# A change to a kernel

A Trainium2 kernel in raw Bass. Each change is traced through the code before it is run; then its result is given, and at the end why.

## The inputs

From the reference program:

~~~python
D_MODEL = 2048
BATCH = 1
SEQ = 256
DEPTH = 2
HEAD_DIM = 128
N_HEADS = D_MODEL // HEAD_DIM
A_Q_HEADS = N_HEADS // 2
A_KV_HEADS = A_Q_HEADS // 4
A_HALF_WINDOW = 128
B_HEADS = N_HEADS - A_Q_HEADS
B_CONFIGS = ((128, 1), (512, 4), (2048, 16))
C_HEADS = N_HEADS
GRID_W = 64
NA_KH = 8
NA_KW = 16
RMS_EPS = 1e-5
NEG = -1e30
A_Q_COLS = A_Q_HEADS * HEAD_DIM
A_KV_COLS = A_KV_HEADS * HEAD_DIM
B_COLS = B_HEADS * HEAD_DIM
AB_WIDTH = A_Q_COLS + B_COLS
AB_SPLITS = (A_Q_COLS,
             A_Q_COLS + A_KV_COLS,
             A_Q_COLS + 2 * A_KV_COLS,
             A_Q_COLS + 2 * A_KV_COLS + B_COLS,
             A_Q_COLS + 2 * A_KV_COLS + 2 * B_COLS,
             A_Q_COLS + 2 * A_KV_COLS + 3 * B_COLS)
AB_IN_COLS = A_Q_COLS + 2 * A_KV_COLS + 3 * B_COLS + AB_WIDTH
C_WIDTH = C_HEADS * HEAD_DIM
C_IN_COLS = 4 * C_WIDTH
DEPTH_2 = 1
POOL_WINDOWS = (2, 4, 8, 16)
POOL_GROUPS = 4
POOL_GROUP_DIM = D_MODEL // 16
GDN_HEAD_DIM = 128
GDN_CONV = 4
def setup_inputs(seed=0):
    out = dict(first_inputs(seed))
    for name, value in second_inputs(seed + 1).items():
        if name != "x":
            out[name + "_2"] = value
    return out
def setup_inputs(seed=0):
    import zlib
    import numpy as np
    out = dict(_drawn_inputs(seed))
    spreads = {}
    factors = {'ln_ab': 7.675,
     'sink_a': 4.877,
     'ln_c': 8.0,
     'rpb_c': 4.262,
     'norm1_w_2': 3.823,
     'pool_b_2': 64.0,
     'gdn_norm_w_2': 23.605,
     'lru_conv_b_2': 10.573,
     'lru_ba_2': 200.0,
     'lru_bx_2': 198.16,
     'norm2_w_2': 12.386,
     'final_norm_w_2': 22.687,
     'pool_scale_2': 7.782}
    for name, (base, spread) in spreads.items():
        noise = np.random.default_rng([zlib.crc32(name.encode()), seed]).standard_normal(out[name].shape)
        drawn = base * np.exp(spread * noise) if base else spread * noise
        out[name] = __import__('jax').numpy.asarray(drawn.astype(out[name].dtype))
    for name, factor in factors.items():
        out[name] = (out[name] * factor).astype(out[name].dtype)
    return out
~~~

## The kernel

This version passes the check below. Parts that the changes do not touch are left out, as marked.

~~~python
from contextlib import ExitStack
import concourse.bass as bass
from concourse import mybir
F32, FR = mybir.dt.float32, mybir.dt.float32r
ALU, ACT, AX_X = mybir.AluOpType, mybir.ActivationFunctionType, mybir.AxisListType.X
P = 128
S = 256
D = 2048
NT = S // P
NK = D // P
PANEL = 512
QK = 4
# ... lines 13 to 41 left out
AB_BY_TOKEN, C_BY_TOKEN = (0, 8), (2, 5, 8, 11)
# ... lines 43 to 59 left out
        self.eng, self.sem, self.n = eng, sem, 0
# ... lines 61 to 68 left out
def program(nc, a):
    ctx = ExitStack()
    with ctx:
        def sb(name, shape, dt=F32):
            return ctx.enter_context(nc.sbuf_tensor(name, shape, dt))
        def sem(name):
            return ctx.enter_context(nc.semaphore(name))
        resid = sb("resid", [P, NT, D])
        act_x = sb("act_x", [P, NK, 2, S], FR)
        act_hi, act_lo = act_x[:, :, 0, :], act_x[:, :, 1, :]
        raw = sb("raw", [P, 4, QK, PANEL])
        w_hi = sb("w_hi", [P, 2, QK, PANEL], FR)
        w_lo = sb("w_lo", [P, 2, QK, PANEL], FR)
# ... lines 82 to 89 left out
        scale_diag = sb("scale_diag", [P, NT, P])
        squared = sb("squared", [P, NT, PANEL])
        sb("apart", [P, APART])
        with nc.sbuf_tensor("proj", [P, 64, S], F32) as proj:
            pass
        ff_gate = sb("ff_gate", [P, NK, S])
        ff_x = sb("ff_x", [P, NK, 2, S], FR)
        ff_hi, ff_lo = ff_x[:, :, 0, :], ff_x[:, :, 1, :]
        acc = ctx.enter_context(nc.psum_tensor("acc", [P, 2, 2 * PANEL], F32))
        aux = ctx.enter_context(nc.psum_tensor("aux", [P, 4, PANEL], F32))
        rpb_rows = a["rpb_rows"]
        x_landed = [sem(f"x_landed{i}") for i in range(4)]
        xt_landed = [sem(f"xt_landed{i}") for i in range(4)]
        piece_landed = [sem(f"piece_landed{i}") for i in range(5)]
        x_begun_landed = sem("x_begun_landed")
# ... lines 105 to 111 stand in the diff
        var_ready, std_ready = sem("var_ready"), sem("std_ready")
        scale_diag_ready, scale_mm, scale_out = sem("scale_diag_ready"), sem("scale_mm"), sem("scale_out")
        turned, hi_act, lo_act = sem("turned"), sem("hi_act"), sem("lo_act")
        ones_ready = sem("ones_ready")
        params_turned, params_ready = sem("params_turned"), sem("params_ready")
        z_ready = sem("z_ready")
        v_turned, v_ready = sem("v_turned"), sem("v_ready")
        scores_ready, biased, neg_max, probs_exp = sem("scores_ready"), sem("biased"), sem("neg_max"), sem("probs_exp")
        probs_ready, probs_turned, probs_out = sem("probs_ready"), sem("probs_turned"), sem("probs_out")
        o_ready, o_out, gated, y_hi, y_lo = (sem(n) for n in ("o_ready", "o_out", "gated", "y_hi", "y_lo"))
        bias_landed = [sem(f"bias_landed{b}") for b in range(2)]
        rpb_landed = [sem(f"rpb_landed{b}") for b in range(2)]
        rpb_spread, bias_masked, mask_landed = sem("rpb_spread"), sem("bias_masked"), sem("mask_landed")
        lnf_landed, mid_landed = sem("lnf_landed"), sem("mid_landed")
        act_chain, dve_chain, pool_chain = sem("act_chain"), sem("dve_chain"), sem("pool_chain")
# ... lines 127 to 193 left out
        wide = lambda v: v.rearrange("p k n -> p (k n)").rearrange("p (k n) -> p k n", n=S)
# ... lines 195 to 251 left out
        def _(sp):
            def load(gp, dst, src, chunks=range(4)):
                for c in chunks:
                    sp.wait_ge(lo_ready, 4 * gp - 3 + c)
# ... lines 256 to 259 left out
            def load_up(gp, w, col):
                load(gp, lambda c: wide(raw[:, c]), up_piece(w, col))
# ... lines 262 to 295 left out
            for k in range(QK):
                load_first(0, k, 1, piece_landed[k] if k < QK - 1 else raw_landed[0])
# ... lines 298 to 302 left out
            load_first(3, 0, QK, raw_landed[3])
            sp.dma_start(ident[:], a["ident"]).then_inc(ident_landed, 16)
            first_up = lambda chunks: load(1, lambda c: wide(raw[:, c]), up_piece(a["w_in_ab"], AB_PANELS[1][0]), chunks)
# ... lines 306 to 316 left out
            for p, (col, _) in enumerate(AB_PANELS):
# ... lines 318 to 320 left out
                elif p > 1:
# ... lines 322 to 351 left out
                for half in range(2):
                    with sp.Fori(0, 4) as q:
                        load_up(gp + q + 4 * half, up, g * D + q * PANEL + half * FFN_GROUPS * D)
                with sp.Fori(0, 4) as q:
                    load_down(gp + q + 8, down, q * PANEL, g * D)
            for t in range(NT):
                for i, piece in enumerate(PIECES):
                    sp.wait_ge(out_ready, 2 * t + i + 1)
                    sp.dma_start(a["out"][t * P:(t + 1) * P, piece], resid[:, t, piece]).then_inc(stored, 16)
            sp.wait_ge(stored, 16 * 3 * NT)
        @block.scalar
        def _(act):
            chain = Chain(act, act_chain)
            copy = lambda out, in_, **k: nc.scalar.activation(out, in_, ACT.Copy, **k)
# ... lines 366 to 372 stand in the diff
                copy(out, halves(h ^ flip)[:, :, 1, :]).then_inc(low_copied, 1)
            def panel(gp, out, between=None, late=False, flip=0):
                for c in range(4):
                    if c % 2 == 1 and not (late and c == 1):
                        low_to(gp, c // 2, out(c // 2), flip)
                    if c < 2:
                        split(gp, c + 2)
                    else:
                        split(gp + 1, c - 2)
                    if late and c == 1:
                        if gp == AT_IN2:
                            act.wait_ge(resid_normed, 1)
                        low_to(gp, 0, out(0), flip)
                    if between:
                        between(c)
            def out_panel(gp, between=None, last=False, begun=False):
                for c in range(4):
                    if c < 2:
                        if not (begun and c == 0):
                            split(gp, c + 2)
                    elif not last:
                        split(gp + 1, c - 2)
# ... lines 395 to 420 left out
            def summed_squares(k, gp0, i):
                act.wait_ge(evacuated, 2 * (gp0 + i + 1))
# ... lines 423 to 425 left out
            def sum_into(k, gp0, gain=None, x_hi=None, also=None, last=False, begun=False):
                for i in range(N_OUT):
                    def between(c):
                        if c == 1 and i > 0:
                            summed_squares(k, gp0, i - 1)
                        if c == 2 and i > 0 and x_hi is not None:
                            high_of_x(k, i - 1, gain, x_hi)
                        if also:
                            also(i, c)
                    out_panel(gp0 + i, between, last=last and i == N_OUT - 1, begun=begun and i == 0)
                if x_hi is not None:
                    high_of_x(k, N_OUT - 1, gain, x_hi)
                summed_squares(k, gp0, N_OUT - 1)
                root(k)
            def high_of_x(k, i, gain, x_hi):
                act.wait_ge(turned, 4 * k + i - 3)
                for j in range(4):
                    kb = 4 * i + j
                    out, x = x_hi[:, kb, :], aux[:, 2 * (i % 2) + j // 2, (j % 2) * S:(j % 2 + 1) * S]
# ... lines 445 to 447 left out
                ins.then_inc(hi_act, 1)
# ... lines 449 to 485 left out
                def between(c):
                    if c % 2 == 0:
                        b = c // 2
                        if not (isinstance(n, int) and n + b == 0):
                            turn_out(layer, n + b - 1, 1 - b)
                        exps(layer, n + b, b)
# ... lines 492 to 495 left out
            def high(layer, j):
# ... lines 497 to 501 left out
            def finish(layer, gp):
                def between(c):
                    if c == 0:
                        turn_out(layer, HEADS - 1, 1)
                        act.wait_ge(evacuated, 2 * gp)
                        silu(0)
                    elif c == 1:
                        silu(1)
                        silu(2)
                        high(layer, 0)
                    else:
                        high(layer, c - 1)
                panel(gp, tile_pair(Z_TILE + 12), between)
                act.wait_ge(evacuated, 2 * (gp + 1))
                silu(3)
                split(gp + 1, 2)
                high(layer, 3)
            def mixers(p, c):
# ... lines 520 to 554 left out
                if (p, c) == (4, 2):
                    act.wait_ge(evacuated, 2 * (AT_IN2 + 4))
# ... lines 557 to 561 left out
                for n in (2, 3) if at == 22 else (at - 20,) if 20 <= at < 38 and at != 23 else ():
                    if c == 0:
                        act.wait_ge(evacuated, 2 * (AT_IN2 + p))
# ... lines 565 to 589 left out
            def middle():
# ... lines 591 to 620 left out
                act.wait_ge(evacuated, 2 * AT_OUT2)
# ... lines 622 to 628 left out
                split(AT_OUT2, 2)
# ... lines 630 to 638 left out
            def ffn():
                def gelu(g, i):
                    def between(c):
                        if c == 0:
                            act.wait_ge(ff_conv, 4 * g + i + 1)
                            gate = ff_gate[:, bass.ds(4 * i, 4), :]
                            nc.scalar.activation(gate, gate, ACT.Gelu_apprx_tanh).then_inc(ff_gelu, 1)
# ... lines 646 to 648 left out
                def val_panel(g, i):
                    gp = g * N_FFN + i + (AT_FFN + 4)
                    def out(h):
                        act.wait_ge(evacuated, 2 * gp + (h - 1))
                        return squared[:, h, :].rearrange("p (j s) -> p j s", j=2)
                    panel(gp, out, gelu(g, i))
                def group(g, last=False):
                    with act.Fori(0, 4) as i:
                        gate_panel(g, i)
                    with act.Fori(0, 4) as i:
                        val_panel(g, i)
                    gp = g * N_FFN + (AT_FFN + 8)
                    if last:
                        last_panels(gp)
                    else:
                        paired(act, 4, lambda i, parity: out_panel(gp + i))
                def last_panels(gp):
                    for i in range(N_OUT - 1):
                        out_panel(gp + i, lambda c: summed_squares(4, gp, i - 1) if c == 1 and i > 0 else None,
                                  last=i == N_OUT - 2)
                    gp = gp + N_OUT - 1
                    for c in range(2):
                        act.wait_ge(raw_landed[c], 16 * gp + 16)
# ... lines 672 to 678 stand in the diff
                        act.wait_ge(last_added, t + 1)
                        nc.scalar.activation(squared[:, t, :], resid[:, t, LAST], ACT.Square,
                                             accum_out=parts[:, t, N_OUT - 1:N_OUT]).then_inc(last_squares, 1)
                        act.wait_ge(last_var, 1)
                        act.wait_ge(last_squares, t + 1)
                        nc.scalar.activation(std[:, t:t + 1], parts[:, t, N_OUT - 1:N_OUT], ACT.Sqrt,
                                             bias=var[:, t:t + 1], scale=1.0 / D).then_inc(last_std, 1)
                        act.wait_ge(last_rstd, t + 1)
                        copy(resid[:, t, LEFT], x_f[:, t, LEFT], scale=rstd[:, t:t + 1]).then_inc(out_left, 1)
                        act.wait_ge(out_left, t + 1)
                        act.dma_start(a["out"][t * P:(t + 1) * P, LEFT], resid[:, t, LEFT]).then_inc(stored, 16)
                group(0)
                with act.Fori(1, FFN_GROUPS - 1) as g:
                    group(g)
                group(FFN_GROUPS - 1, last=True)
            act.dma_start(flat_proj[:, 48 * S - NK:49 * S], a["x_begun"]).then_inc(x_begun_landed, 16)
            act.dma_start(xt[:, 1:4, :], a["xt"][P:PANEL, :].rearrange("(k p) s -> p k s", p=P)).then_inc(xt_landed[0], 16)
            def first_high(i):
# ... lines 697 to 699 left out
                ins.then_inc(hi_act, 1)
# ... lines 701 to 703 left out
            act.wait_ge(ones_ready, 1)
            nc.scalar.activation(std, ones[:, 0:NT], ACT.Sqrt).then_inc(chain.sem, 1)
            chain.n += 1
            for k in range(QK):
                act.wait_ge(*((x_begun_landed, 16) if k == 0 else (xt_landed[0], 16)))
                copy(act_hi[:, k, :], xt[:, k, :], scale=first_gain[:, k:k + 1]
                     ).then_inc(begun_x_hi if k < QK - 1 else hi_act, 1)
                act.wait_ge(piece_landed[k] if k < QK - 1 else raw_landed[0], 16)
                copy(w_hi[:, 0, k], raw[:, 0, k]).then_inc(begun_hi if k < QK - 1 else hi_ready, 1)
            def split_halves(c):
                act.wait_ge(piece_landed[c + 2], 16)
                copy(w_hi[:, c % 2, 0:2], raw[:, c, 0:2]).then_inc(begun_hi, 1)
                act.wait_ge(raw_landed[c], 16)
                copy(w_hi[:, c % 2, 2:4], raw[:, c, 2:4]).then_inc(hi_ready, 1)
# ... lines 718 to 724 stand in the diff
                if c == 2:
                    first_squares(0)
                    first_squares(1)
                elif c == 3:
                    first_squares(2)
                    first_squares(3)
                    root(0)
            out_panel(AT_AB, last_of_x, begun=True)
            def parameters(c):
                if c == 0:
                    act.wait_ge(params_turned, 3)
                    copy(params[:, 0:PR_END], aux[:, 2, 0:PR_END]).then_inc(params_ready, 1)
                    act.wait_ge(params_ready, 1)
            for b in range(2):
# ... lines 739 to 762 left out
                        out_panel(AT_C + p, hook)
                    else:
                        panel(AT_C + p, tile_pair(step * r + tile), hook, flip=flipped(p, C_BY_TOKEN))
            finish(1, AT_C + N_C - 1)
            sum_into(2, AT_OUT_C, PR_N1, act_hi, begun=True)
            for p in range(N_IN2):
                panel(AT_IN2 + p, tile_pair(4 * IN2_PANELS[p]), lambda c: mixers(p, c), late=p == 0)
            middle()
            sum_into(3, AT_OUT2, PR_N2, ff_hi, begun=True)
            act.dma_start(final_gain, row_of(a["final_norm_w_2"], D)).then_inc(final_landed, 16)
            ffn()
        @block.vector
        def _(dve):
            chain = Chain(dve, dve_chain)
# ... lines 777 to 783 stand in the diff
                for c in range(3 if unfinished else 4):
                    if before:
                        before(c)
                    if c == (2 if late else 1):
                        dve.wait_ge(w_used, 4 * gp + 2)
                        out(0)
                    if c == 3:
                        dve.wait_ge(w_used, 4 * gp + 4)
                        out(1)
                    if c < 2:
                        split(gp, c + 2)
                    else:
                        split(gp + 1, c - 2)
                    if between:
                        between(c)
            def out_panel(gp, out, between=None, last=False, begun=False, before=None):
                for c in range(4):
                    if before:
                        before(c)
                    if c == 3 and out:
                        dve.wait_ge(w_used, 4 * gp + 4)
                        out()
                    if c < 2:
                        if not (begun and c == 0):
                            split(gp, c + 2)
                    elif not last:
                        split(gp + 1, c - 2)
                    if between:
                        between(c)
            def to_tokens(tile, bank):
                for t in range(NT):
                    ins = ts(proj[:, tile:tile + 4, t * P:(t + 1) * P], by_head(bank, t), rstd[:, t:t + 1], None, ALU.mult)
                ins.then_inc(evacuated, 2)
            def to_tile(tile, h, n, flip=0):
# ... lines 818 to 821 left out
                tt(out, out, scaled_tokens(2), ALU.mult).then_inc(evacuated, 1)
            def add_resid(i, parity):
                cols = resid[:, :, bass.ds(i * PANEL, PANEL)]
                tt(cols, cols, acc[:, parity, :].rearrange("p (t n) -> p t n", t=NT), ALU.add).then_inc(evacuated, 2)
# ... lines 826 to 849 left out
                def out(h):
                    if h == 0:
                        scale_row(k)
                    to_tile(tile, h, n, flip)
                return out
            def sum_and_gain(gp0, gain, landed):
                def after(i, parity):
# ... lines 857 to 859 left out
                    dve.wait_ge(evacuated, 2 * (gp0 + i + 1))
# ... lines 861 to 875 left out
            def low_of_x(k, i, gain, x_hi, x_lo):
                dve.wait_ge(hi_act, 4 * k + i + 1)
                for j in range(4):
                    kb = 4 * i + j
                    out, hi = x_lo[:, kb, :], x_hi[:, kb, :].bitcast(F32)
# ... lines 881 to 884 left out
                ins.then_inc(lo_act, 1)
            def out_panels(k, gp0, out, gain, x_hi, x_lo, begun=False):
                for i in range(N_OUT):
                    def between(c):
                        if c == 2 and i > 0:
                            low_of_x(k, i - 1, gain, x_hi, x_lo)
                    out_panel(gp0 + i, lambda: out(i), between, begun=begun and i == 0)
                low_of_x(k, N_OUT - 1, gain, x_hi, x_lo)
# ... lines 893 to 932 left out
                def between(c):
                    b = c // 2
                    if c % 2 == 0:
                        if turned_v(layer, n + b):
                            v_out()
                        bias_and_max(layer, n + b, b)
                        if not (isinstance(n, int) and n < 2):
                            out_out(layer, n + b - 2)
# ... lines 941 to 950 left out
            def low(layer, j):
# ... lines 952 to 957 left out
            def finish(layer, gp, n):
                def between(c):
                    if c == 0:
                        out_out(layer, HEADS - 2)
                        dve.wait_ge(o_out, HEADS * layer + 12)
                        gate(layer, 0)
                    elif c == 1:
                        gate(layer, 1)
                        low(layer, 0)
                    elif c == 2:
                        out_out(layer, HEADS - 1)
                        gate(layer, 2)
                        low(layer, 1)
                    else:
                        low(layer, 2)
                panel(gp, lambda h: to_tile(Z_TILE + 12, h, n), between)
                gate(layer, 3)
                low(layer, 3)
            def conv_rows(outs, ins_, taps, biases, n_taps, begun=0):
                for j in range(begun, n_taps):
                    for out, x, tap, bias_ in zip(outs, ins_, taps, biases):
# ... lines 979 to 981 left out
                        elif j == 0:
# ... lines 983 to 997 left out
            def mixers(p, c):
                lru_a, m2, i_in, xc, gr = (tiles(t0, LRU_B) for t0 in (CONV0 + 12, XR0, CONV0 + 6, SPARE0, GR0))
                at = 4 * p + c
                if c == 0 and p > 0:
                    dve.wait_ge(evacuated, 2 * (AT_IN2 + p))
# ... lines 1003 to 1107 left out
            def middle():
# ... lines 1109 to 1140 left out
                dve.wait_ge(w_used, 4 * AT_OUT2)
                to_tile(4 * IN2_PANELS[N_IN2 - 1], 1, LOW_IN2 + N_IN2 - 1)
                split(AT_OUT2, 1)
                def better(r, last=False, amid=None):
# ... lines 1145 to 1147 left out
                    if amid:
                        amid()
                    for g in range(3):
                        dve.wait_ge(x_back_mm, 3 * r + g + 1)
                        if last:
# ... lines 1153 to 1156 left out
                def low_of(y, first, n):
                    tt(act_lo[:, first:first + n, :], y, act_hi[:, first:first + n, :].bitcast(F32), ALU.subtract
                       ).then_inc(mid_split, 1)
                dve.wait_ge(mid_hi, 1)
                better(0, amid=lambda: low_of(tiles(U0, POOL_G), 0, POOL_G))
                better(1, amid=lambda: low_of(tiles(XR0, LRU_B), POOL_G + GDN_H, LRU_B))
                with dve.Fori(2, 4) as r:
                    better(r)
                better(4, last=True)
# ... lines 1166 to 1180 left out
                split(AT_OUT2, 2)
# ... lines 1182 to 1194 left out
                def low_part(j):
                    dve.wait_ge(mid_hi, j + 2)
                    hi = act_hi[:, POOL_G + 2 * j:POOL_G + 2 * j + 2, :].bitcast(F32)
                    tt(act_lo[:, POOL_G + 2 * j:POOL_G + 2 * j + 2, :], y(j), hi, ALU.subtract).then_inc(gdn_split, 1)
# ... lines 1199 to 1206 left out
            def ffn():
                def gate_out(n, i, h):
# ... lines 1209 to 1212 left out
                    tt(out, out, scaled_tokens(2), ALU.mult).then_inc(evacuated, 1)
                def conv_gate(gp, g, base, i):
                    dve.wait_ge(evacuated, 2 * (gp + i) + 2)
# ... lines 1216 to 1220 left out
                    def between(c):
                        if c == 0:
                            dve.wait_ge(ff_gelu, 4 * g + i + 1)
                            gate = ff_gate[:, bass.ds(4 * i, 4), :]
                            tt(gate, gate, scaled_tokens(4), ALU.mult).then_inc(ff_scaled, 1)
                    return between
                def val_out(g, n, i, h):
# ... lines 1228 to 1234 left out
                    tt(gate, gate, val, ALU.mult).then_inc(evacuated, 1)
# ... lines 1236 to 1239 left out
                    def out(h):
                        if first and h == 0:
                            scale_row(3)
                        gate_out(n, i, h)
                    def between(c):
                        if c == 3:
                            conv_gate(gp, g, base, i)
                    panel(gp + i, out, between)
                def val_panel(g, i):
                    n = 8 * g + (i + (LOW_FFN + 4))
                    panel(g * N_FFN + i + (AT_FFN + 4), lambda h: val_out(g, n, i, h), scaled_gate(g, i))
                def down(g, last=False):
                    gp = g * N_FFN + (AT_FFN + 8)
                    if last:
                        after = sum_and_gain(gp, final_gain, final_landed)
                        for i in range(2):
                            out_panel(gp + i, lambda: after(i, i % 2))
                        for c in range(2, 4):
                            split(gp + 2, c)
                        for c in range(2):
# ... lines 1260 to 1269 stand in the diff
                    with dve.Fori(first, 4) as i:
                        gate_panel(g, i)
                    with dve.Fori(0, 4) as i:
                        val_panel(g, i)
                gate_panel(0, 0, first=True)
                ups(0, first=1)
                down(0)
                with dve.Fori(1, FFN_GROUPS - 1) as g:
                    ups(g)
                    down(g)
                ups(FFN_GROUPS - 1)
                down(FFN_GROUPS - 1, last=True)
                chain.n = base + 8 * FFN_GROUPS
            nc.vector.memset(ones[:], 1.0).then_inc(ones_ready, 1)
            nc.vector.memset(eps, 1e-6)
            chain.link(nc.vector.memset(sinks[:, A_HEADS:HEADS], NEG))
            def first_low(i):
                dve.wait_ge(hi_act, i + 1)
                for kb in range(4 * i, 4 * i + 4):
                    ins = stt(act_lo[:, kb, :], xt[:, kb, :], first_gain[:, kb:kb + 1],
                              act_hi[:, kb, :].bitcast(F32), ALU.mult, ALU.subtract)
                ins.then_inc(lo_act, 1)
            for k in range(QK):
                last = k == QK - 1
                dve.wait_ge(*((hi_act, 1) if last else (begun_x_hi, k + 1)))
                stt(act_lo[:, k, :], xt[:, k, :], first_gain[:, k:k + 1], act_hi[:, k, :].bitcast(F32),
                    ALU.mult, ALU.subtract).then_inc(lo_act if last else begun_x_lo, 1)
                dve.wait_ge(*((hi_ready, 1) if last else (begun_hi, k + 1)))
                tt(w_lo[:, 0, k], raw[:, 0, k], w_hi[:, 0, k].bitcast(F32), ALU.subtract
                   ).then_inc(lo_ready if last else begun_lo, 1)
            def split_halves(c):
                dve.wait_ge(begun_hi, QK - 1 + c)
                tt(w_lo[:, c % 2, 0:2], raw[:, c, 0:2], w_hi[:, c % 2, 0:2].bitcast(F32), ALU.subtract).then_inc(begun_lo, 1)
                dve.wait_ge(hi_ready, c + 1)
                tt(w_lo[:, c % 2, 2:4], raw[:, c, 2:4], w_hi[:, c % 2, 2:4].bitcast(F32), ALU.subtract).then_inc(lo_ready, 1)
# ... lines 1305 to 1307 left out
            dve.wait_ge(w_used, 1)
# ... lines 1309 to 1311 left out
            def first_norm(c):
                if c == 0:
                    dve.wait_ge(ident_landed, 16)
                    token_norm(0, 1e-5)
                    dve.wait_ge(w_used, 4)
# ... lines 1317 to 1327 left out
            out_panels(1, AT_OUT_AB, lambda i: add_resid(i, i % 2), PR_LN_C, act_hi, act_lo)
# ... lines 1329 to 1350 left out
            out_panels(2, AT_OUT_C, lambda i: with_gain(i, i % 2), PR_N1, act_hi, act_lo)
# ... lines 1352 to 1364 left out
            for t in range(NT):
# ... lines 1366 to 1375 left out
                for piece in PIECES:
                    ts(resid[:, t, piece], x_f[:, t, piece], rstd[:, one], None, ALU.mult).then_inc(out_ready, 1)
        @block.gpsimd
        def _(pool):
# ... lines 1380 to 1389 left out
            pool.wait_ge(evacuated, 2 * (AT_IN2 + 1))
# ... lines 1391 to 1422 left out
            for g in range(3):
                pool.wait_ge(w1_ready, 3 * 4 + g + 1)
                tt(gBm[:, 4 * g:4 * g + 4, upper], gB[:, 4 * g:4 * g + 4, upper],
                   const(M_LEVEL + 6)[:, upper].unsqueeze(1).broadcast_to([P, 4, P // 2]), mul).then_inc(level_masked, 1)
            with pool.Fori(0, FFN_GROUPS) as g:
                with pool.Fori(0, 4) as i:
                    pool.wait_ge(evacuated, 2 * (g * N_FFN + i) + 2 * (AT_FFN + 5))
                    y = ff_gate[:, bass.ds(4 * i, 4), :]
                    hi, lo = act_hi[:, bass.ds(4 * i, 4), :], act_lo[:, bass.ds(4 * i, 4), :]
                    copy(hi, y).then_inc(ff_val, 1)
                    pool.wait_ge(ff_val, 4 * g + i + 1)
                    tt(lo, y, hi.bitcast(F32), sub).then_inc(ff_split, 1)
        @block.tensor
        def _(pe):
# ... lines 1437 to 1443 stand in the diff
                    for k in ks:
                        for t in range(NT):
                            mm(out(t), x(act_hi, k, t), w_hi[:, c % 2, k, :], start=(c == 0 and k == 0), stop=False)
# ... lines 1447 to 1453 stand in the diff
                            ins = mm(out(t), x(act_hi, k, t), w_lo[:, c % 2, k, :], start=False,
                                     stop=(c == 3 and k == QK - 1))
# ... lines 1456 to 1467 stand in the diff
                for c in range(4):
                    x = lambda v, k, t: v[:, 4 * c + k, t * P:(t + 1) * P]
                    pe.wait_ge(hi_ready, 4 * gp + c + 1)
# ... lines 1471 to 1477 stand in the diff
                            ins = mm(out(t), x(act_hi, k, t), w_lo[:, c % 2, k, :], start=False,
                                     stop=(c == 3 and k == QK - 1))
                    ins.then_inc(w_used, 1)
# ... lines 1481 to 1516 stand in the diff
                out = lambda t: acc[:, 0, t * PANEL:(t + 1) * PANEL]
                if part == 0:
                    pe.wait_ge(mid_split, c + 1)
                    pe.wait_ge(hi_ready, 4 * gp + c + 1)
                if part == 4:
                    pe.wait_ge(lo_ready, 4 * gp + c + 1)
# ... lines 1523 to 1529 stand in the diff
                            ins = mm(out(t), x(act_hi, k, t), w_lo[:, c, k, :], start=False, stop=False)
                if part == 5:
                    ins.then_inc(w_used, 1)
            def deproject(gp0, n, hi, lo, ready=None, between=None, order=range(4), begun=0):
                for i in range(n):
                    gp = gp0 + i
                    if not (begun and i == 0):
                        pe.wait_ge(evacuated, 2 * gp - 1 if i == 0 else 2 * gp - 2)
                    out = lambda t: acc[:, i % 2, t * PANEL:(t + 1) * PANEL]
                    for c in range(begun if i == 0 else 0, 4):
                        if between:
                            between(i, c)
                        if i == 0 and ready:
                            ready(c)
                        x = lambda v, k, t: v[:, 4 * order[c] + k, t * P:(t + 1) * P]
                        pe.wait_ge(hi_ready, 4 * gp + c + 1)
# ... lines 1546 to 1552 stand in the diff
                                ins = mm(out(t), x(hi, k, t), w_lo[:, c % 2, k, :], start=False,
                                         stop=(c == 3 and k == QK - 1))
                        ins.then_inc(w_used, 1)
            def last_panel(gp):
                pe.wait_ge(evacuated, 2 * gp - 2)
                for t in range(NT):
                    out = acc[:, 1, t * PANEL:(t + 1) * PANEL]
                    for c in range(4):
                        if t == 0:
                            pe.wait_ge(hi_ready, 4 * gp + c + 1)
                            pe.wait_ge(lo_ready, 4 * gp + c + 1)
                        high, low = (late(2 * c), late(2 * c + 1)) if c < 2 else (w_hi[:, c - 2], w_lo[:, c - 2])
                        for k in range(QK):
                            x = lambda v: v[:, 4 * c + k, t * P:(t + 1) * P]
                            mm(out, x(act_hi), high[:, k, :], start=(c == 0 and k == 0), stop=False)
                            mm(out, x(act_hi), low[:, k, :], start=False, stop=False)
                            ins = mm(out, x(act_lo), high[:, k, :], start=False, stop=(c == 3 and k == QK - 1))
                    ins.then_inc(half_done, 1)
            def turn(k, i, rows):
                if i >= 2:
                    pe.wait_ge(lo_act, 4 * k + i - 1)
# ... lines 1574 to 1578 left out
            def turn_summed(k, gp0, i):
# ... lines 1580 to 1582 left out
                else:
                    pe.wait_ge(evacuated, 2 * (gp0 + i + 1))
                    turn(k, i, resid)
            def turning(k, gp0):
                def between(i, c):
                    if i > 0 and c == 2:
                        turn_summed(k, gp0, i - 1)
# ... lines 1590 to 1606 left out
            def first_of(k, gp0=0):
                def ready(quarter):
                    if k > 0:
                        pe.wait_ge(lo_act, 4 * k + quarter + 1)
                def within(c):
                    if k in (1, 3) and c == 0:
                        turn_summed(k, gp0, 3)
                def amid(c):
                    if k == 2 and c == 0:
                        turn_summed(k, gp0, 3)
                    if k == 0 and c == 2:
                        turn_params()
                    if c == (2 if k == 2 else 1):
                        spread_scale(k)
                return {"ready": ready, "within": within, "amid": amid, "after_out": True}
            def turn_v_and_scores(layer, n, b):
                n0 = HEADS * layer
                pe.wait_ge(evacuated, 2 * needs(layer, n))
# ... lines 1625 to 1634 left out
                for t in range(NT):
                    keys = keys_of(layer, t)
                    ins = mm(aux[:, b, t * S + keys.start:t * S + keys.stop], q[:, t * P:(t + 1) * P], k[:, keys],
                             start=(t == 0), stop=True, skip_group_check=True)
# ... lines 1639 to 1649 left out
            def outputs(layer, n, b):
# ... lines 1651 to 1658 left out
                for k in range(NT):
                    seen = keys_of(layer, k)
                    ins = mm(aux[:, 2, S + seen.start:S + seen.stop], values[:, k, :], PT(b)[:, k, seen],
                             start=(k == 0), stop=(k == 1), skip_group_check=True)
                ins.then_inc(o_ready, 1)
            def attend(layer, n):
                def between(c):
                    if c % 2 == 0:
                        b = c // 2
                        turn_v_and_scores(layer, n + b, b)
                        if not (isinstance(n, int) and n + b == 0):
                            turn_probs(layer, n + b - 1, 1 - b)
                        if not (isinstance(n, int) and n < 2):
                            outputs(layer, n + b - 2, b)
                return between
            def finish(layer):
                def between(c):
                    if c == 0:
                        turn_probs(layer, HEADS - 1, 1)
                        outputs(layer, HEADS - 2, 0)
                    elif c == 2:
                        outputs(layer, HEADS - 1, 1)
                return between
            def attention_layer(layer):
                if layer == 0:
                    first_panel()
                    panel(1, act_x, flip=flipped(1, AB_BY_TOKEN), **first_of(0))
                    for p in range(2, N_AB - 1):
# ... lines 1687 to 1691 left out
                        else:
                            panel(p, act_x, hook, flip=flipped(p, AB_BY_TOKEN), after_out=p - 1 in AB_BY_TOKEN)
                    panel(N_AB - 1, act_x, finish(0))
                else:
# ... lines 1696 to 1698 left out
                    for r in range(2):
                        for i, (_, _, head) in enumerate(C_SIX):
# ... lines 1701 to 1704 left out
                            else:
                                panel(AT_C + p, act_x, hook, flip=flipped(p, C_BY_TOKEN),
                                      after_out=p - 1 in C_BY_TOKEN)
                    panel(AT_C + N_C - 1, act_x, finish(1))
            def mixers(p, c):
                if (p, c) == (0, 3):
                    pe.wait_ge(gw_low, 1)
                    for k in range(NK):
                        w_h, w_l = gw_hi[:, 12 * k:12 * k + 12], gw_lo[:, 12 * k:12 * k + 12]
                        mm(aux[0:12, 0, 0:S], w_h, act_hi[:, k, :], start=(k == 0), stop=False)
                        mm(aux[0:12, 0, 0:S], w_h, act_lo[:, k, :], start=False, stop=False)
# ... lines 1716 to 1766 left out
            def middle():
                pe.wait_ge(silu_done, 3)
                pe.wait_ge(decay_exp, 3)
                for h in range(GDN_H):
# ... lines 1771 to 1773 left out
                    low, high = aux[:, h % 2, :], aux[:, 2 + h % 2, :]
                    for t in range(NT):
                        kt = k[:, t * P:(t + 1) * P]
                        mm(low[:, S + t * P:S + (t + 1) * P], kt, kt, start=True, stop=True)
                    mm(high[:, 0:S], k[:, 0:P], q, start=True, stop=True)
                    mm(high[:, S:S + P], k[:, P:S], q[:, P:S], start=True, stop=True)
                    mm(high[:, S + P:2 * S], k[:, 0:P], k[:, P:S], start=True, stop=True).then_inc(gram_ready, 1)
# ... lines 1781 to 1795 left out
                pe.wait_ge(evacuated, 2 * AT_OUT2 - 1)
# ... lines 1797 to 1813 left out
                pe.wait_ge(evacuated, 2 * AT_OUT2)
# ... lines 1815 to 1885 left out
                for part in range(4):
                    out_part(1, part)
# ... lines 1888 to 1892 left out
                for part in range(4, 6):
                    out_part(1, part)
# ... lines 1895 to 1908 left out
            deproject(AT_OUT2, N_OUT, act_hi, act_lo, mixed, between=turning(3, AT_OUT2), order=OUT2_ORDER, begun=2)
            for g in range(FFN_GROUPS):
# ... lines 1911 to 1913 left out
                else:
                    panel(gp, ff_x, after_out=True)
                for i in range(1, 8):
                    panel(gp + i, ff_x)
                deproject(gp + 8, 4 if g < FFN_GROUPS - 1 else 3, act_hi, act_lo,
# ... lines 1919 to 1984 left out
~~~

## The check

Each version is built for the chip and then run in the instruction-level simulator with its race detector on. The run must end, and the outputs must be finite and agree with the reference within bounds. A version can fail by a data race, a semaphore race, a deadlock, NaN or inf, wrong values, a read of memory that it has not written, or a refusal by the build. The simulator fills memory that was never written with NaN and refuses most reads of bytes that still belong to an earlier tile.

## Change 1, to the kernel above

~~~diff
--- before.py
+++ after.py
@@ -105,7 +105,7 @@
         begun_hi, begun_lo, begun_x_hi, begun_x_lo = (sem(n) for n in ("begun_hi", "begun_lo", "begun_x_hi", "begun_x_lo"))
         const_landed, sinks_landed, ident_landed = sem("const_landed"), sem("sinks_landed"), sem("ident_landed")
         raw_landed = [sem(f"raw_landed{c}") for c in range(4)]
-        hi_ready, lo_ready, w_used = sem("hi_ready"), sem("lo_ready"), sem("w_used")
+        hi_ready, lo_ready, hi_used, w_used = sem("hi_ready"), sem("lo_ready"), sem("hi_used"), sem("w_used")
         low_copied, summed, evacuated = sem("low_copied"), sem("summed"), sem("evacuated")
         resid_normed = sem("resid_normed")
         squares, squares_of_f, x_f_ready = (sem(n) for n in ("squares", "squares_of_f", "x_f_ready"))
@@ -366,7 +366,7 @@
             def split(gp, c, first=False):
                 act.wait_ge(raw_landed[c], 16 * gp + 16)
                 if not first:
-                    act.wait_ge(w_used, 4 * gp + c - 1)
+                    act.wait_ge(hi_used, 4 * gp + c - 1)
                 copy(w_hi[:, c % 2], raw[:, c]).then_inc(hi_ready, 1)
             def low_to(gp, h, out, flip):
                 act.wait_ge(w_used, 4 * gp + (2 * h + 2))
@@ -672,7 +672,7 @@
                         copy(late(2 * c), raw[:, c]).then_inc(hi_ready, 1)
                     for c in range(2, 4):
                         act.wait_ge(raw_landed[c], 16 * gp + 16)
-                        act.wait_ge(w_used, 4 * gp + c - 3)
+                        act.wait_ge(hi_used, 4 * gp + c - 3)
                         copy(w_hi[:, c - 2], raw[:, c]).then_inc(hi_ready, 1)
                     summed_squares(4, gp - (N_OUT - 1), N_OUT - 2)
                     for t in range(NT):
@@ -718,7 +718,7 @@
             first_high(1)
             split_halves(1)
             first_high(2)
-            act.wait_ge(w_used, 1)
+            act.wait_ge(hi_used, 1)
             split_halves(2)
             first_high(3)
             def last_of_x(c):
@@ -777,7 +777,8 @@
             tt = nc.vector.tensor_tensor
             ts = nc.vector.tensor_scalar
             stt = nc.vector.scalar_tensor_tensor
-            def split(gp, c):
+            def split(gp, c, used=-1):
+                dve.wait_ge(w_used, 4 * gp + c + used)
                 dve.wait_ge(hi_ready, 4 * gp + c + 1)
                 tt(w_lo[:, c % 2], raw[:, c], w_hi[:, c % 2].bitcast(F32), ALU.subtract).then_inc(lo_ready, 1)
             def panel(gp, out, between=None, before=None, late=False, unfinished=False):
@@ -1260,10 +1261,10 @@
                             dve.wait_ge(hi_ready, 4 * (gp + 3) + c + 1)
                             tt(late(2 * c + 1), raw[:, c], late(2 * c).bitcast(F32), ALU.subtract
                                ).then_inc(lo_ready, 1)
-                        split(gp + 3, 2)
+                        split(gp + 3, 2, used=-3)
                         dve.wait_ge(w_used, 4 * (gp + 2) + 4)
                         after(2, 0)
-                        split(gp + 3, 3)
+                        split(gp + 3, 3, used=-3)
                     else:
                         paired(dve, 4, lambda i, parity: out_panel(gp + i, lambda: add_resid(i, parity)))
                 def ups(g, first=0):
@@ -1437,7 +1438,7 @@
             mm = nc.tensor.matmul
             def first_panel():
                 out = lambda t: acc[:, 0, t * PANEL:(t + 1) * PANEL]
-                def piece(c, ks, x_hi, x_lo, high, low):
+                def piece(c, ks, x_hi, x_lo, high, low, last=False):
                     x = lambda v, k, t: v[:, 4 * c + k, t * P:(t + 1) * P]
                     pe.wait_ge(*x_hi)
                     pe.wait_ge(*high)
@@ -1447,7 +1448,9 @@
                     pe.wait_ge(*x_lo)
                     for k in ks:
                         for t in range(NT):
-                            mm(out(t), x(act_lo, k, t), w_hi[:, c % 2, k, :], start=False, stop=False)
+                            ins = mm(out(t), x(act_lo, k, t), w_hi[:, c % 2, k, :], start=False, stop=False)
+                    if last:
+                        ins.then_inc(hi_used, 1)
                     pe.wait_ge(*low)
                     for k in ks:
                         for t in range(NT):
@@ -1456,12 +1459,12 @@
                     return ins
                 for k in range(QK - 1):
                     piece(0, (k,), (begun_x_hi, k + 1), (begun_x_lo, k + 1), (begun_hi, k + 1), (begun_lo, k + 1))
-                piece(0, (QK - 1,), (hi_act, 1), (lo_act, 1), (hi_ready, 1), (lo_ready, 1)).then_inc(w_used, 1)
+                piece(0, (QK - 1,), (hi_act, 1), (lo_act, 1), (hi_ready, 1), (lo_ready, 1), last=True).then_inc(w_used, 1)
                 for c in range(1, 3):
                     x_hi, x_lo = (hi_act, c + 1), (lo_act, c + 1)
                     piece(c, (0, 1), x_hi, x_lo, (begun_hi, QK - 1 + c), (begun_lo, QK - 1 + c))
-                    piece(c, (2, 3), x_hi, x_lo, (hi_ready, c + 1), (lo_ready, c + 1)).then_inc(w_used, 1)
-                piece(3, range(QK), (hi_act, 4), (lo_act, 4), (hi_ready, 4), (lo_ready, 4)).then_inc(w_used, 1)
+                    piece(c, (2, 3), x_hi, x_lo, (hi_ready, c + 1), (lo_ready, c + 1), last=True).then_inc(w_used, 1)
+                piece(3, range(QK), (hi_act, 4), (lo_act, 4), (hi_ready, 4), (lo_ready, 4), last=True).then_inc(w_used, 1)
             def token_panel(gp, bank, between=None):
                 pe.wait_ge(evacuated, 2 * gp - 1)
                 out = lambda t: acc[:, bank, t * PANEL:(t + 1) * PANEL]
@@ -1471,7 +1474,8 @@
                     for k in range(QK):
                         for t in range(NT):
                             mm(out(t), x(act_hi, k, t), w_hi[:, c % 2, k, :], start=(c == 0 and k == 0), stop=False)
-                            mm(out(t), x(act_lo, k, t), w_hi[:, c % 2, k, :], start=False, stop=False)
+                            ins = mm(out(t), x(act_lo, k, t), w_hi[:, c % 2, k, :], start=False, stop=False)
+                    ins.then_inc(hi_used, 1)
                     pe.wait_ge(lo_ready, 4 * gp + c + 1)
                     for k in range(QK):
                         for t in range(NT):
@@ -1481,36 +1485,43 @@
                     if between:
                         between(c)
             def panel(gp, x, between=None, ready=None, within=None, amid=None, after_out=False, flip=0):
-                for c in range(4):
-                    h, r = c // 2, c % 2
-                    if r == 0 and after_out:
-                        if gp > 1 or h > 0:
-                            pe.wait_ge(evacuated, 2 * gp - 2 + 2 * h)
-                    elif r == 0 and gp > 0:
-                        pe.wait_ge(evacuated, 2 * gp - 1 + h)
+                for h in range(2):
+                    if not after_out:
+                        if gp > 0:
+                            pe.wait_ge(evacuated, 2 * gp - 1 + h)
+                    elif gp > 1 or h > 0:
+                        pe.wait_ge(evacuated, 2 * gp - 2 + 2 * h)
                     out = lambda j: acc[:, h ^ flip, j * PANEL:(j + 1) * PANEL]
-                    pe.wait_ge(hi_ready, 4 * gp + c + 1)
-                    for q in range(2):
-                        if ready and h == 0:
-                            ready(2 * r + q)
+                    for r in range(2):
+                        c = 2 * h + r
+                        pe.wait_ge(hi_ready, 4 * gp + c + 1)
+                        for q in range(2):
+                            if ready and h == 0:
+                                ready(2 * r + q)
+                            for j in range(2):
+                                for k in range(4 * q, 4 * q + 4):
+                                    ins = mm(out(j), wide(w_hi[:, r])[:, k, j * P:(j + 1) * P],
+                                             x[:, 8 * r + k, :, :].rearrange("p a s -> p (a s)"),
+                                             start=(r == 0 and k == 0), stop=False, skip_group_check=True)
+                            if q == 1:
+                                ins.then_inc(hi_used, 1)
+                            elif within:
+                                within(c)
+                        if amid:
+                            amid(c)
+                        if between and r == 0:
+                            between(c)
+                    for r in range(2):
+                        c = 2 * h + r
+                        pe.wait_ge(lo_ready, 4 * gp + c + 1)
                         for j in range(2):
-                            for k in range(4 * q, 4 * q + 4):
-                                mm(out(j), wide(w_hi[:, c % 2])[:, k, j * P:(j + 1) * P],
-                                   x[:, 8 * r + k, :, :].rearrange("p a s -> p (a s)"),
-                                   start=(r == 0 and k == 0), stop=False, skip_group_check=True)
-                        if within and q == 0:
-                            within(c)
-                    if amid:
-                        amid(c)
-                    pe.wait_ge(lo_ready, 4 * gp + c + 1)
-                    for j in range(2):
-                        for k in range(8):
-                            ins = mm(out(j)[:, 0:S], wide(w_lo[:, c % 2])[:, k, j * P:(j + 1) * P],
-                                     x[:, 8 * r + k, 0, :], start=False, stop=(r == 1 and k == 7),
-                                     skip_group_check=True)
-                    ins.then_inc(w_used, 1)
+                            for k in range(8):
+                                ins = mm(out(j)[:, 0:S], wide(w_lo[:, r])[:, k, j * P:(j + 1) * P],
+                                         x[:, 8 * r + k, 0, :], start=False, stop=(r == 1 and k == 7),
+                                         skip_group_check=True)
+                        ins.then_inc(w_used, 1)
                     if between:
-                        between(c)
+                        between(2 * h + 1)
             def out_part(c, part):
                 gp = AT_OUT2
                 x = lambda v, k, t: v[:, 4 * OUT2_ORDER[c] + k, t * P:(t + 1) * P]
@@ -1523,7 +1534,9 @@
                 if part < 4:
                     for t in range(NT):
                         mm(out(t), x(act_hi, part, t), w_hi[:, c, part, :], start=(c == 0 and part == 0), stop=False)
-                        mm(out(t), x(act_lo, part, t), w_hi[:, c, part, :], start=False, stop=False)
+                        ins = mm(out(t), x(act_lo, part, t), w_hi[:, c, part, :], start=False, stop=False)
+                    if part == 3:
+                        ins.then_inc(hi_used, 1)
                 else:
                     for k in (2 * part - 8, 2 * part - 7):
                         for t in range(NT):
@@ -1546,7 +1559,8 @@
                         for k in range(QK):
                             for t in range(NT):
                                 mm(out(t), x(hi, k, t), w_hi[:, c % 2, k, :], start=(c == 0 and k == 0), stop=False)
-                                mm(out(t), x(lo, k, t), w_hi[:, c % 2, k, :], start=False, stop=False)
+                                ins = mm(out(t), x(lo, k, t), w_hi[:, c % 2, k, :], start=False, stop=False)
+                        ins.then_inc(hi_used, 1)
                         pe.wait_ge(lo_ready, 4 * gp + c + 1)
                         for k in range(QK):
                             for t in range(NT):
~~~

### Trace

1. Hunks in order.
   - `hi_used` is a new semaphore.
   - ACT `split` waits `hi_used` instead of `w_used`. So does the last-panel write of `w_hi[:, c - 2]`, and so does the first-panel wait before `split_halves(2)`.
   - DVE `split` gains `dve.wait_ge(w_used, 4 * gp + c + used)`. The last group passes `used=-3`.
   - PE `first_panel`, `token_panel`, `out_part` and `deproject` increment `hi_used` after the last matmul that reads `w_hi`.
   - PE `panel` is reordered: the high products of two chunks, then the low products of both, with `between` for r == 0 moved ahead of the low products.

2. Counts of `hi_used`. `first_panel` gives 1 (chunk 0), 2 (chunks 1 and 2 through the loop) and 1 (chunk 3), so 4. `token_panel` gives 4, one per c. `panel` gives one at q == 1 for each (h, r), so 4. In `deproject` with `begun=2`, 2 come from the loop and 2 from `out_part` at part 3 for c = 0 and 1. So chunk n = 4*gp+c raises the count to n+1, as `w_used` did. `last_panel` raises neither, and nothing printed waits for more. The counts agree.

3. DVE slot guard. Writing `w_lo` for chunk n waits `w_used` n-1, so the low products of chunk n-2 are over. That is the same slot, since n and n-2 have equal parity. For gp=1, c=0 it waits 3, which is chunk 2 of panel 0 and slot 0. In the last panel, c=2 writes slot 0 and waits 4*(gp+3)-1, which is chunk 2 of the panel before; c=3 waits 4*(gp+3), its chunk 3. Two late chunks stand between, hence -3 in place of -1. `w_lo` is guarded against PE.

4. ACT slot guard against PE. Writing `w_hi` for chunk n waits `hi_used` n-1, meaning the high matmuls of chunk n-2 are complete. The increment sits on the last such matmul, and the Trainium skill's PSUM page says an engine-attached update fires on completion and that matmuls complete in program order. PE's reads are covered.

5. `w_hi` has a second reader. DVE `split` runs `tt(w_lo[:, c % 2], raw[:, c], w_hi[:, c % 2].bitcast(F32), ALU.subtract).then_inc(lo_ready, 1)`. Question: what holds ACT's write of chunk n until DVE's read for chunk n-2 is done, that is `lo_ready` at n-1? Before the change, `w_used` n-1 came after PE's `pe.wait_ge(lo_ready, ...)` for chunk n-2, so it implied DVE's read. Now `hi_used` is raised ahead of that wait.

6. Other orderings that could cover it, by hand in a tile `panel` with gp=3, chunk 14 (c=2, slot 0).
   - ACT at c == 0 calls `split(3, 2)`: `raw_landed[2]` at 64, `hi_used` at 13, then a write to `w_hi[:, 0]`.
   - `hi_used` 13 needs only the high products of chunk 12. PE waited `hi_ready` 13 for those, and before them the low products of chunks 10 and 11 (`lo_ready` 12).
   - DVE's read for chunk 12 raises `lo_ready` to 13, which nothing here requires.
   - The load of chunk 14 waits `lo_ready` at 4*3-3+2 = 11, which is too low.
   - ACT's last `low_to` before this point is `low_to(2, 1)`, waiting `w_used` 12, which implies `lo_ready` 12 only.

   The read and the overwrite of `w_hi[:, 0]` are therefore not ordered by these lines.

7. Neighbour slot, same panel: chunk 15 at c == 1. `low_to(3, 0)` runs first and waits `w_used` 14, and PE reached that only after `lo_ready` 14. That closes chunk 13's read in tile panels. `out_panel` has no `low_to`, though.

8. `deproject`, a middle chunk n: `hi_used` n-1 follows the high products of chunk n-2; PE's last low wait before it was for chunk n-3, `lo_ready` n-2. Again one short of n-1. ACT `out_panel` calls `split(gp, c + 2)` with no wait on `lo_ready`, and a `Fori` group of the feed-forward passes no `between` at all: `paired(act, 4, lambda i, parity: out_panel(gp + i))`. So no optional hook closes it there either. The window opens whenever DVE is busy, for instance with `add_resid` before `split(gp + 1, 1)`.

9. First panel. `piece(0, (3,), ..., last=True)` raises `hi_used` 1 before `pe.wait_ge(*low)` with `(lo_ready, 1)`. ACT then waits `hi_used` 1 and `split_halves(2)` writes `w_hi[:, 0, 0:2]`, then `2:4`. Rows 0 to 2 were read before `begun_lo` 1 to 3, for which PE waited in earlier pieces, so the first copy is safe. DVE reads `w_hi[:, 0, 3]` for `lo_ready` 1, and no printed line orders that before the second copy. The body of `first_high` is partly left out, so this place rests on unseen lines; steps 6 and 8 do not.

10. Deadlock through the new `panel` order. DVE `split(gp, 2)` now waits `w_used` 4*gp+1, which PE reaches after `between(0)` and the high products of chunk 4*gp+1. Those need `hi_ready` 4*gp+2, raised by ACT in the panel before. DVE c=1 waits `w_used` 4*gp+2 for `out(0)`; PE's low products need `lo_ready` 4*gp+2, raised in the panel before too. At h=1 PE needs `hi_ready` 4*gp+4 from ACT's c=1, whose `low_to` needs `w_used` 4*gp+2, already met. The weight pipeline makes no cycle. The attention hook could make one if PE's `between(0)` waited on a result of DVE's own `between(0)`; those waits are left out, so that stays undecided.

11. Accumulation in `panel`. `start` falls at r == 0, k == 0 for each j, and j=0 and j=1 occupy separate 512-column banks. The low products with `start=False` come later in PE order, so `out(j)[:, 0:S]` adds to set bits. `stop` is on the last low product of r == 1. The sums are unchanged.

12. Weighing. The surest fault is the lost order between DVE's read of `w_hi` for chunk n-2 and ACT's overwrite with chunk n, present in `panel` and `deproject` alike. It needs no special schedule to be unordered, and the race detector is on. Wrong values would only be its consequence, and a hang through the attention hook is a weaker possibility. The forecast is a data race on `w_hi`.

Verdict before the run: it fails with a data race (chance of passing: 6 in 100).

### Result

The version failed with a data race.

~~~text
RaceCondition: Single-core race (core 0)
WRITE(w_hi) without proper synchronization with prior op READ(w_hi) which is DVE instruction #11, but this WRITE is only synchronized with DVE instructions through #10.
Prior Instruction I-2768 : DVE TensorTensor wait:S[hi_ready]>=1 out=[dt.float32r@w_lo_set+1536:[[4096, 128], [1, 512]]] in=[dt.float32@raw_set+1536:[[8192, 128], [1, 512]], dt.float32@w_hi_set+1536:[[4096, 128], [1, 512]]] op=AluOpType.subtract  update:S[lo_ready]++1
Current Instruction I-751 : ACT Activation wait:S[raw_landed2]>=16 out=[dt.float32r@w_hi_set+1024:[[4096, 128], [1, 1024]]] in=[dt.float32@raw_set+5120:[[8192, 128], [1, 1024]], 0, 1, 0] func=ActivationFunctionType.Copy  update:S[hi_ready]++1
~~~

## Trying a fix

Step 9 found this place: I-2768 is DVE's read of `w_hi[:, 0, 3]` at offset 1536, raising `lo_ready` to 1, and I-751 is ACT's second copy in `split_halves(2)`, offset 1024 and 1024 long. Steps 5 to 8 name the same gap in `split`; the last panel shares it.

~~~diff
--- before.py
+++ after.py
@@ -368,4 +368,5 @@
                 if not first:
                     act.wait_ge(hi_used, 4 * gp + c - 1)
+                    act.wait_ge(lo_ready, 4 * gp + c - 1)
                 copy(w_hi[:, c % 2], raw[:, c]).then_inc(hi_ready, 1)
             def low_to(gp, h, out, flip):
@@ -674,4 +675,5 @@
                         act.wait_ge(raw_landed[c], 16 * gp + 16)
                         act.wait_ge(hi_used, 4 * gp + c - 3)
+                        act.wait_ge(lo_ready, 4 * gp + c - 3)
                         copy(w_hi[:, c - 2], raw[:, c]).then_inc(hi_ready, 1)
                     summed_squares(4, gp - (N_OUT - 1), N_OUT - 2)
@@ -720,4 +722,5 @@
             first_high(2)
             act.wait_ge(hi_used, 1)
+            act.wait_ge(lo_ready, 1)
             split_halves(2)
             first_high(3)
~~~

Each `w_hi` overwrite now waits for PE through `hi_used` and for DVE through `lo_ready`, at the chunk that last filled the slot. The old `w_used` wait already implied each `lo_ready` count, so the new waits demand nothing more than the passing kernel did. The remaining risk is the new `panel` order: `between(0)` and `between(2)` now precede a `w_used` increment that DVE `split` awaits, and a left-out hook could close a cycle. Chance of passing: 80 in 100.

The patched version passed the check.

The run confirms that the reported pair is ordered and that the new `panel` order does not hang in the simulator; the patched version was not run on a chip. The patch cures the fault, and the `hi_used` and `lo_ready` waits of each patched overwrite of `w_hi` still do not cover PE's low products of the chunk that last filled the slot; `low_to` waits on `w_used` as before. "Each `w_hi` overwrite now waits" leans on left-out lines: `split` with `first=True` skips both waits, and no printed call passes it. No run tested the hunks in `split` or the last panel alone. "The last panel shares it" is false. There chunk n overwrites the `w_hi` of chunk n-4, and ACT first waits for `raw_landed[c]`. The printed `load` waits for `lo_ready` at n-3 before it refills `raw[:, c]`, and DVE's subtraction for chunk n-4 reads both `raw` and `w_hi`. The body of `load_down` is left out, but its refill of `raw[:, c]` must follow that same instruction, so the `lo_ready` wait added there is redundant.

## Why change 1 failed

The deciding rule comes from the code: `w_hi` has two readers, and `hi_used` speaks for PE's read of a chunk but is raised ahead of PE's wait on `lo_ready` for DVE's read of it. Before change 1, `w_used` was raised after PE's wait on `lo_ready`, so it carried DVE's read along. The Trainium skill's architecture page says engines are independent and unsynchronized access to one memory is a real hazard: on a chip DVE could subtract the wrong weights (not run).

The trace in hindsight. The forecast was right, by the real cause. Step 5 decided it; step 9 named the reported pair but set it aside as resting on unseen lines.

Step 7: "That closes chunk 13's read in tile panels" is false for the `late` panel, where at `c == 1` `split(gp, 3)` runs before `low_to(gp, 0)`.

Step 9: "steps 6 and 8 do not" is false for step 6. Which hook ACT runs in the panel before is left out; one that calls `exps`, whose body is left out too, could order such a pair by a wait there on DVE work issued after the read. Step 8's hookless group stands on the printed lines, though the body of `paired` is left out; no run names it.

Step 10's doubt about a hang is settled in the simulator: the patched version keeps PE's new order, only adds waits, and passes.

Step 11: "The sums are unchanged" holds for the terms added, not for their order. The high products of r == 1 now come before the low products of r == 0, so fp32 rounding may differ; the patched version shows that the bounds still hold.

To carry over. When a buffer's release wait moves to an earlier semaphore, list every engine that reads the buffer. Check that the new count, or another wait ahead of the overwrite, still implies each read, including one formerly covered only through another engine's wait.
